# Moving the query, key and weight transposes of the attention branch from TensorE to DMA, and moving the GLA constants into rotating work tiles

A Trainium2 kernel in Tile, reviewed for correctness before it was run.

## The reference

~~~python
import jax, jax.numpy as jnp
from jax import lax
import numpy as np
D_MODEL = 2048
BATCH = 1
SEQ = 512
DEPTH = 2
D_MIX = D_MODEL
CONV_W = D_MIX // 4
CONV_K = 3
SB_HEADS = 8
SB_HD = 128
SB_W = SB_HEADS * SB_HD
SB_BLOCK = 128
GLA_HEADS = 4
GLA_W = D_MIX - CONV_W - SB_W
GLA_DV = GLA_W // GLA_HEADS
GLA_DK = GLA_DV // 2
GLA_LR = 16
GLA_TAU = 16.0
GLA_CHUNK = 64
EPS = 1e-6
IN_SPLITS = (CONV_W,) * 4 + (SB_W,) * 4 + (GLA_HEADS * GLA_DK,) * 2 + (GLA_W,) * 2 + (GLA_LR,)
N_IN = sum(IN_SPLITS)
kernel_name = "hybrid_conv_stickbreak_gla_parallel"
def _rmsnorm(x, g):
    xf = x.astype(jnp.float32)
    y = xf * lax.rsqrt(jnp.mean(xf * xf, axis=-1, keepdims=True) + EPS)
    return y * g.astype(jnp.float32)
def _short_conv(h, b_gate, c_gate, w, bias):
    u = c_gate * h
    y = lax.conv_general_dilated(
        u, w[:, None, :], window_strides=(1,), padding=[(CONV_K - 1, 0)],
        dimension_numbers=("NWC", "WIO", "NWC"), feature_group_count=CONV_W)
    return b_gate.astype(jnp.float32) * (y + bias).astype(jnp.float32)
def _stick_breaking(q, k, v):
    b, s, nh, hd = q.shape
    qh = q.transpose(0, 2, 1, 3) * (hd ** -0.5)
    kh = k.transpose(0, 2, 1, 3)
    vh = v.transpose(0, 2, 1, 3)
    kpos = jnp.arange(s)
    def block(i):
        start = i * SB_BLOCK
        qb = lax.dynamic_slice_in_dim(qh, start, SB_BLOCK, axis=2)
        z = jnp.einsum("bhqd,bhkd->bhqk", qb, kh)
        qpos = start + jnp.arange(SB_BLOCK)
        mask = kpos[None, :] < qpos[:, None]
        log_keep = jnp.where(mask, jax.nn.log_sigmoid(-z), 0.0)
        later = lax.cumsum(log_keep, axis=3, reverse=True) - log_keep
        w = jnp.where(mask, jnp.exp(jax.nn.log_sigmoid(z) + later), 0.0)
        return jnp.einsum("bhqk,bhkd->bhqd", w, vh)
    out = lax.map(block, jnp.arange(s // SB_BLOCK))
    return out.transpose(1, 0, 3, 2, 4).reshape(b, s, nh * hd)
def _gla(q, k, v, g):
    b, s, nh, dk = q.shape
    dv = v.shape[-1]
    nc = s // GLA_CHUNK
    q = q * (dk ** -0.5)
    def to_chunks(t):
        return t.reshape(b, nc, GLA_CHUNK, nh, t.shape[-1]).transpose(1, 0, 3, 2, 4)
    causal = jnp.tril(jnp.ones((GLA_CHUNK, GLA_CHUNK), dtype=bool))[:, :, None]
    def step(state, inp):
        qc, kc, vc, gc = inp
        cum = jnp.cumsum(gc, axis=2)
        o_inter = jnp.einsum("bhck,bhkv->bhcv", qc * jnp.exp(cum), state)
        diff = cum[:, :, :, None, :] - cum[:, :, None, :, :]
        decay = jnp.where(causal, jnp.exp(jnp.minimum(diff, 0.0)), 0.0)
        att = jnp.einsum("bhtk,bhsk,bhtsk->bhts", qc, kc, decay)
        o_intra = jnp.einsum("bhts,bhsv->bhtv", att, vc)
        last = cum[:, :, -1:, :]
        k_dec = kc * jnp.exp(last - cum)
        new_state = state * jnp.exp(last[:, :, 0, :, None]) + jnp.einsum("bhsk,bhsv->bhkv", k_dec, vc)
        return new_state, o_inter + o_intra
    init = jnp.zeros((b, nh, dk, dv), jnp.float32)
    _, o = lax.scan(step, init, (to_chunks(q), to_chunks(k), to_chunks(v), to_chunks(g)))
    return o.transpose(1, 0, 3, 2, 4).reshape(b, s, nh, dv)
def _layer(x, norm_g, w_in, conv_w, conv_b, sb_qn_g, sb_kn_g, gla_w_up, gla_b_up, gla_on_g, w_out):
    b, s, _ = x.shape
    h = _rmsnorm(x, norm_g).astype(x.dtype)
    proj = h @ w_in
    split_points = np.cumsum(IN_SPLITS)[:-1].tolist()
    (cv_h, cv_b, cv_c, cv_g,
     sb_q, sb_k, sb_v, sb_g,
     gl_q, gl_k, gl_v, gl_g, gl_lr) = jnp.split(proj, split_points, axis=-1)
    f32 = jnp.float32
    y_conv = _short_conv(cv_h, cv_b, cv_c, conv_w, conv_b) * jax.nn.silu(cv_g.astype(f32))
    q = _rmsnorm(sb_q.reshape(b, s, SB_HEADS, SB_HD), sb_qn_g)
    k = _rmsnorm(sb_k.reshape(b, s, SB_HEADS, SB_HD), sb_kn_g)
    v = sb_v.reshape(b, s, SB_HEADS, SB_HD).astype(f32)
    y_sb = _stick_breaking(q, k, v) * jax.nn.silu(sb_g.astype(f32))
    g = jax.nn.log_sigmoid((gl_lr @ gla_w_up + gla_b_up).astype(f32)) / GLA_TAU
    o = _gla(gl_q.reshape(b, s, GLA_HEADS, GLA_DK).astype(f32),
             gl_k.reshape(b, s, GLA_HEADS, GLA_DK).astype(f32),
             gl_v.reshape(b, s, GLA_HEADS, GLA_DV).astype(f32),
             g.reshape(b, s, GLA_HEADS, GLA_DK))
    y_gla = _rmsnorm(o, gla_on_g).reshape(b, s, GLA_W) * jax.nn.silu(gl_g.astype(f32))
    mix = jnp.concatenate([y_conv, y_sb, y_gla], axis=-1).astype(x.dtype)
    return x + mix @ w_out
def setup_inputs(seed: int = 0) -> dict:
    key = jax.random.key(seed)
    ks = jax.random.split(key, 12)
    f32 = jnp.float32
    n = lambda k, shape: jax.random.normal(k, shape, f32)
    x = n(ks[0], (BATCH, SEQ, D_MODEL))
    norm_g = 1.0 + 0.02 * n(ks[1], (DEPTH, D_MODEL))
    w_in = n(ks[2], (DEPTH, D_MODEL, N_IN)) * D_MODEL ** -0.5
    conv_w = n(ks[3], (DEPTH, CONV_K, CONV_W)) * CONV_K ** -0.5
    conv_b = 0.02 * n(ks[4], (DEPTH, CONV_W))
    sb_qn_g = 1.0 + 0.02 * n(ks[5], (DEPTH, SB_HD))
    sb_kn_g = 1.0 + 0.02 * n(ks[6], (DEPTH, SB_HD))
    gla_w_up = n(ks[7], (DEPTH, GLA_LR, GLA_HEADS * GLA_DK)) * GLA_LR ** -0.5
    gla_b_up = 0.02 * n(ks[8], (DEPTH, GLA_HEADS * GLA_DK))
    gla_on_g = 1.0 + 0.02 * n(ks[9], (DEPTH, GLA_DV))
    w_out = n(ks[10], (DEPTH, D_MIX, D_MODEL)) * (D_MIX ** -0.5) * 0.5
    return {"x": x, "norm_g": norm_g, "w_in": w_in, "conv_w": conv_w, "conv_b": conv_b,
            "sb_qn_g": sb_qn_g, "sb_kn_g": sb_kn_g, "gla_w_up": gla_w_up, "gla_b_up": gla_b_up,
            "gla_on_g": gla_on_g, "w_out": w_out}
def reference(x, norm_g, w_in, conv_w, conv_b, sb_qn_g, sb_kn_g, gla_w_up, gla_b_up, gla_on_g, w_out):
    h = x
    for l in range(DEPTH):
        h = _layer(h, norm_g[l], w_in[l], conv_w[l], conv_b[l], sb_qn_g[l], sb_kn_g[l],
                   gla_w_up[l], gla_b_up[l], gla_on_g[l], w_out[l])
    return h
_drawn_inputs = setup_inputs
def setup_inputs(seed=0):
    import zlib
    import numpy as np
    out = dict(_drawn_inputs(seed))
    spreads = {}
    factors = {'norm_g': 4.135,
     'conv_b': 26.472,
     'sb_qn_g': 35.278,
     'sb_kn_g': 35.661,
     'gla_b_up': 63.602,
     'gla_on_g': 64.0}
    for name, (base, spread) in spreads.items():
        noise = np.random.default_rng([zlib.crc32(name.encode()), seed]).standard_normal(out[name].shape)
        drawn = base * np.exp(spread * noise) if base else spread * noise
        out[name] = __import__('jax').numpy.asarray(drawn.astype(out[name].dtype))
    for name, factor in factors.items():
        out[name] = (out[name] * factor).astype(out[name].dtype)
    return out
~~~

## The kernel before

This version passed the check below.

Parts that the change does not touch are left out, as marked.

~~~python
import concourse.bass as bass
import concourse.tile as tile
from concourse import bass_isa, mybir
from concourse._compat import with_exitstack
F32 = mybir.dt.float32
F16 = mybir.dt.float16
BF16 = mybir.dt.bfloat16
I32 = mybir.dt.int32
U8 = mybir.dt.uint8
AF = mybir.ActivationFunctionType
ALU = mybir.AluOpType
AX = mybir.AxisListType
LNEXP = "natural_log_exp_and_others"
PSUM = bass.MemoryType.PSUM
DRAM = bass.MemoryType.DRAM
P = 128
EPS = 1e-6
TAU = 16.0
XBITS = 8.0
RED = bass_isa.ReduceOp
CV_H, CV_B, CV_C, CV_G = 0, 512, 1024, 1536
SB_Q, SB_K, SB_V, SB_G = 2048, 3072, 4096, 5120
GL_Q, GL_K, GL_V, GL_G, GL_LR = 6144, 6400, 6656, 7168, 7680
CHUNKS = ((((3, 0), (2, 512)), ((0, 0, 256), (1, 256, 256), (2, 512, 256), (3, 768, 128))),
          (((0, 0), (1, 128)), ((0, 0, 256), (1, 256, 128))))
@with_exitstack
def hybrid_trunk(ctx, tc, x, norm_g, w_in, conv_w, conv_b, sb_qn_g, sb_kn_g,
                 gla_w_up, gla_b_up, gla_on_g, w_out, out):
    nc = tc.nc
    V, S, G, T = nc.vector, nc.scalar, nc.gpsimd, nc.tensor
    depth, D = norm_g.shape
    seq = x.shape[1]
    KT = D // P
    NT = seq // P
    HK = KT // 2
    GW = 256
    LR = 16
    GX = GW + LR
    NG = D // GW
    const = ctx.enter_context(tc.tile_pool(name="const", bufs=1))
    stage = ctx.enter_context(tc.tile_pool(name="stage", bufs=3))
    wpool = ctx.enter_context(tc.tile_pool(name="wpool", bufs=3))
    big = ctx.enter_context(tc.tile_pool(name="big", bufs=4))
    work = ctx.enter_context(tc.tile_pool(name="work", bufs=2))
    small = ctx.enter_context(tc.tile_pool(name="small", bufs=2))
    psp = ctx.enter_context(tc.tile_pool(name="psp", bufs=3, space=PSUM))
    psz = ctx.enter_context(tc.tile_pool(name="psz", bufs=2, space=PSUM))
    psm = ctx.enter_context(tc.tile_pool(name="psm", bufs=1, space=PSUM))
    dram = ctx.enter_context(tc.tile_pool(name="dram", bufs=1, space=DRAM))
# ... lines 50 to 53 left out
    def sm(n, tag, bufs=None):
        return small.tile([P, n], F32, tag=tag, name=nm(tag), bufs=bufs)
    def wk(shape, tag, bufs=None, dt=F32):
        return work.tile(shape, dt, tag=tag, name=nm(tag), bufs=bufs)
    def newbig(tag, shape, dt):
        return big.tile(shape, dt, tag="big", name=nm(tag))
    def bank(pool, tag):
        return pool.tile([P, 512], F32, tag=tag, name=nm("ps" + tag))
    def bank2():
        return psz.tile([P, 2, 512], F32, tag="z", name=nm("psz"))
    S.preload_act_table_set(LNEXP)
    xin = x.rearrange("b s d -> (b s) d")
    xs = dram.tile([seq, D], F32, tag="xs", name="xs")
    xt = [newbig("x", [P, 2, D], F32) for _ in range(2)]
    def xload(t):
        nc.sync.dma_start(xt[t // 2][:, t % 2, :], xin[t * P:(t + 1) * P, :])
    grow = wk([4, D // 4], "e")
    nc.sync.dma_start(grow, norm_g[0].rearrange("(r c) -> r c", r=4))
    ngr = const.tile([P, depth, KT], F32, tag="ngr", name="ngr")
    S.dma_start(ngr, norm_g.rearrange("l (p k) -> p l k", k=KT))
# ... lines 74 to 76 left out
    ones = const.tile([P, 1], F32, tag="ones", name="ones")
    V.memset(ones, 1.0)
    epst = const.tile([P, 1], F32, tag="epst", name="epst")
    V.memset(epst, EPS)
    colno = wk([P, P], "gy", 1)
    V.tensor_tensor_scan(colno, ones.to_broadcast([P, P]), ones.to_broadcast([P, P]), -1.0, ALU.mult, ALU.add)
    parno = wk([P, 32], "raw", 1)
    V.transpose(parno, colno[:, :32])
    for q in range(1, 4):
# ... lines 86 to 88 left out
    ident = const.tile([P, P], F32, tag="ident", name="ident")
    V.tensor_scalar(ident, colno, pno, None, ALU.is_equal)
    LEV = [64, 32, 16, 8, 4, 2, 1, 0]
    masks = const.tile([P, len(LEV), P], U8, tag="masks", name="masks")
    def make_masks():
        bits = wk([P, 2, P], "e", dt=I32)
        V.tensor_copy(bits[:, 0, :], colno)
        V.tensor_copy(bits[:, 1, :], pno.to_broadcast([P, P]))
        V.tensor_tensor(bits[:, 0, :], bits[:, 0, :], bits[:, 1, :], ALU.bitwise_xor)
        far = bits[:, 1, :].bitcast(F32)
        V.tensor_copy(far, bits[:, 0, :])
        V.tensor_scalar(bits[:, 1, :], bits[:, 1, :], 0x7F800000, None, ALU.bitwise_and)
        for li, h in enumerate(LEV):
            V.tensor_scalar(masks[:, li, :], far, float(h), None, ALU.is_equal)
    avg = const.tile([P, P], F32, tag="avg", name="avg")
    G.memset(avg, 1.0 / P)
    lrT = const.tile([P, seq], F32, tag="lrT", name="lrT")
    G.memset(lrT, 0.0)
    wup = const.tile([P, depth, 256], F32, tag="wup", name="wup")
    G.memset(wup, 0.0)
    attd = const.tile([P, NT, 2, P], F32, tag="attd", name="attd")
    att16 = [const.tile([P, NT, 2, P], F16, tag=f"att{i}", name=f"att{i}") for i in range(2)]
    HT = P // 2
    src16 = [[const.tile([P, seq], F16, tag=f"src{b}{i}", name=f"src{b}{i}") for i in range(2)] for b in range(2)]
    tgt16 = [[const.tile([P, NT, 2, HT], F16, tag=f"tgt{b}{i}", name=f"tgt{b}{i}") for i in range(2)] for b in range(2)]
    G.memset(attd, 0.0)
    def gains(l):
        gb = [wk([P, D // 2], "g") for _ in range(2)]
        for h in range(2):
            S.dma_start(gb[h], norm_g[l, h * (D // 2):(h + 1) * (D // 2)].partition_broadcast(P))
        return gb
    NP = depth * (12 + 4 + 1 + 1 + 2 + 1)
    prow = wk([NP, P], "e")
    base = {}
    rows = []
    r = 0
    for nm_, ap, n in (
        ("cw", conv_w.rearrange("l j (k c) -> (l j k) c", c=P), depth * 12),
        ("cb", conv_b.rearrange("l (k c) -> (l k) c", c=P), depth * 4),
        ("qn", sb_qn_g, depth),
        ("kn", sb_kn_g, depth),
        ("bu", gla_b_up.rearrange("l (k c) -> (l k) c", c=P), depth * 2),
        ("on", gla_on_g, depth),
    ):
        rows.append((prow[r:r + n, :], ap))
        base[nm_] = r
        r += n
    rows.append((wup[:LR], gla_w_up.rearrange("l r c -> r l c")))
    par = const.tile([P, NP], F32, tag="par", name="par")
    def pcol(k, i):
        return par[:, base[k] + i:base[k] + i + 1]
    def allmax(src, n, tag):
        gm = sm(n, tag + "gm")
        G.partition_all_reduce(gm, src, P, RED.absmax)
        return gm
    def pow2(dst, m, lift, tag):
        c = sm(dst.shape[-1], tag + "pc")
        V.tensor_scalar(c, m, 2.0 ** -90, None, ALU.max)
        V.tensor_scalar(c.bitcast(I32), c.bitcast(I32), 0x7F800000, None, ALU.bitwise_and)
        V.tensor_scalar(dst, c, 2.0 ** lift, None, ALU.mult)
    def rsqrt(dst, src, scale, n, tag):
        r0 = sm(n, tag + "r0")
        S.activation(r0, src, AF.Ln, scale=scale, bias=epst)
        S.activation(r0, r0, AF.Exp, scale=-0.5)
        m = sm(n, tag + "rm")
        V.tensor_scalar(m, src, scale, EPS, ALU.mult, ALU.add)
        t = sm(n, tag + "rt")
        V.scalar_tensor_tensor(t, r0, -0.5, r0, ALU.mult, ALU.mult)
        V.tensor_tensor(t, t, m, ALU.mult)
        V.scalar_tensor_tensor(dst, t, 1.5, r0, ALU.add, ALU.mult)
    xun = const.tile([P, depth], F32, tag="xun", name="xun")
    kg = const.tile([P, depth], F32, tag="kg", name="kg")
    zun = const.tile([P, depth], F32, tag="zun", name="zun")
    nzun = const.tile([P, depth], F32, tag="nzun", name="nzun")
    nbu = const.tile([P, depth, 2], F32, tag="nbu", name="nbu")
    onmax = const.tile([P, depth], F32, tag="onmax", name="onmax")
    gmx = sm(depth, "gmx")
    V.tensor_reduce(gmx, ngr, AX.X, ALU.max, apply_absolute_value=True)
    gps = bank(psm, "m")
    T.transpose(gps[:depth, :P], gmx, ident)
    gtop = sm(depth + 1, "gtop")
    V.tensor_reduce(gtop[:depth, depth:], gps[:depth, :P], AX.X, ALU.max)
    V.tensor_scalar(gtop[:depth, :depth], ident[:depth, :depth], gtop[:depth, depth:], None, ALU.mult)
    T.matmul(gps[:, P:P + depth], ones[:depth].to_broadcast([depth, P]), gtop[:depth, :depth], start=True, stop=True)
    pow2(xun, gps[:, P:P + depth], -XBITS, "x")
    xsc = const.tile([P, depth], F32, tag="xsc", name="xsc")
    V.tensor_scalar(xsc.bitcast(I32), xun.bitcast(I32), -1.0, float(254 << 23), ALU.mult, ALU.add)
    gb = []
    sel = sm(4, "sel")[:4]
    V.tensor_scalar(sel, ident[:4, :4], xsc[:4, 0:1], None, ALU.mult)
    def spread(h):
        ps = bank2()
        for i in range(2):
            r = 2 * h + i
            T.matmul(ps[:, i, :], sel[:, r:r + 1].to_broadcast([4, P]), grow, start=True, stop=True)
        gb.append(wk([P, D // 2], "g"))
        S.activation(gb[h], ps.rearrange("p a c -> p (a c)"), AF.Copy)
    identb = const.tile([P, P], BF16, tag="identb", name="identb")
    V.tensor_copy(identb, ident)
    negi = wk([P, P], "ga", dt=F16)
    V.tensor_scalar(negi, ident, -1.0, None, ALU.mult)
    cmask = const.tile([P, P], BF16, tag="cmask", name="cmask")
    V.tensor_scalar(cmask, colno, pno, -1e30, ALU.is_ge, ALU.mult)
    def layer_consts():
        pps = bank(psm, "m")
        T.transpose(pps[:, :NP], prow, ident[:NP, :NP])
        V.tensor_copy(par, pps[:, :NP])
        for l in range(depth):
            V.tensor_reduce(onmax[:, l:l + 1], pcol("on", l), AX.X, ALU.max, apply_absolute_value=True)
            V.tensor_scalar(onmax[:, l:l + 1], onmax[:, l:l + 1], float(P) ** 0.5, None, ALU.mult)
            gq = sm(2, "kg")
            V.scalar_tensor_tensor(gq[:, 0:1], pcol("qn", l), float(P) ** -0.5, pcol("kn", l), ALU.mult, ALU.mult)
            V.tensor_scalar(gq[:, 1:2], allmax(gq[:, 0:1], 1, "k"), 2.0 ** -20, None, ALU.max)
            pow2(zun[:, l:l + 1], gq[:, 1:2], -20.0, "k")
            V.tensor_scalar(nzun[:, l:l + 1], zun[:, l:l + 1], -1.0, None, ALU.mult)
            V.reciprocal(gq[:, 1:2], zun[:, l:l + 1])
            V.tensor_scalar(kg[:, l:l + 1], gq[:, 0:1], gq[:, 1:2], 2.0 ** -10, ALU.mult, ALU.mult)
            V.tensor_scalar(nbu[:, l, :], par[:, base["bu"] + 2 * l:base["bu"] + 2 * l + 2], -1.0, None, ALU.mult)
    specs = []
    for l in range(depth):
        for cols in ([(GL_V, GW)], [(GL_V + GW, GW), (GL_LR, LR)], [(GL_Q, GW)], [(GL_K, GW)],
                     [(GL_G, GW)], [(GL_G + GW, GW)]):
            specs.append((l, w_in, cols))
        conv = [[(l, w_in, [(c0 + j * GW, GW)]) for c0 in (CV_H, CV_C, CV_G, CV_B)] for j in range(2)]
        specs += conv[0]
        for j in range(4):
            for c0 in (SB_V, SB_G, SB_Q, SB_K):
                specs.append((l, w_in, [(c0 + j * GW, GW)]))
        specs += conv[1]
        for gi in range(NG):
            specs.append((l, w_out, [(gi * GW, GW)]))
    ratio = {}
    loaded = {}
    cursor = [0]
    def load(i):
        if i < 3:
            load_(i)
        else:
            with tc.high_priority():
                load_(i)
    staged, peak, scales = {}, {}, {}
    def fetch(i):
        l, src, cols = specs[i]
        staged[i] = st = []
        for h in range(2):
            s_ = stage.tile([P, HK, GX], F32, tag="st", name=nm("st"))
            o = 0
            for c0, w in cols:
                nc.sync.dma_start(
                    s_[:, :, o:o + w],
                    src[l, h * HK * P:(h + 1) * HK * P, c0:c0 + w].rearrange("(k p) n -> p k n", p=P))
                o += w
            st.append(s_)
# ... lines 242 to 269 left out
    def whi(i, h):
        n = sum(c[1] for c in specs[i][2])
        wh = wpool.tile([P, HK, GX], F16, tag="wh", name=nm("wh"))
        wl = wpool.tile([P, HK, GX], F16, tag="wl", name=nm("wl"))
# ... lines 274 to 320 left out
    xps = {}
    def xhigh(t, h, dst):
        xv = xt[t // 2][:, t % 2, :]
        xps[t, h] = ps = bank2().rearrange("p a (k c) -> p (a k) c", c=P)
# ... lines 325 to 328 left out
        S.activation(dst[0][:, t, h * HK:(h + 1) * HK, :], ps, AF.Copy)
    def xlow(t, h, dst, on_pe):
        ps = xps.pop((t, h))
        xh, xl = (a[:, t, h * HK:(h + 1) * HK, :] for a in dst)
# ... lines 333 to 337 left out
        S.activation(xl, ps, AF.Copy)
    def xprep(l, t, dst):
        xnorm(l, t)
        for h in range(2):
# ... lines 342 to 402 left out
    for l in range(depth):
# ... lines 404 to 448 left out
        def gate(ps, u, mx=None):
            g = wk([P, 2, seq], "g")
            for c in range(2):
                y = wk([P, seq], "gy", 1)
                S.activation(y, ps[c], AF.Copy, scale=u)
                a = wk([P, seq], "ga")
                S.activation(a, y, AF.Abs)
                S.activation(a, a, AF.Exp, scale=-1.0)
                S.activation(a, a, AF.Ln, bias=1.0)
                V.scalar_tensor_tensor(a, y, 0.0, a, ALU.min, ALU.subtract)
                S.activation(a, a, AF.Exp)
                V.tensor_tensor(g[:, c, :], y, a, ALU.mult)
            if mx is not None:
                V.tensor_reduce(mx, g, AX.XY, ALU.max, apply_absolute_value=True)
            return g
        mix = halves("m")
        mh, ml = mix
        pmix = sm(8, "pmix")
        def mixscale(j, m, tag, top=11.0):
            pow2(pmix[:, j:j + 1], m, -top, tag)
            s_ = sm(1, tag + "smix")
            V.reciprocal(s_, pmix[:, j:j + 1])
            return s_
        def mixsplit(k, y, s_, t0=0):
            y3 = y.rearrange("p (t c) -> p t c", c=P)
            ts_ = slice(t0, t0 + y3.shape[1])
            S.activation(mh[:, ts_, k, :], y3, AF.Copy, scale=s_)
            V.scalar_tensor_tensor(ml[:, ts_, k, :], y3, s_, mh[:, ts_, k, :], ALU.mult, ALU.subtract)
        gv = [wk([P, 2, NT, GW], "v", dt=F16) for _ in range(2)]
        gu = sm(2, "gu")
        def split_v(v, t, o):
            S.activation(v[:, 0, t, :], o, AF.Copy, scale=2.0 ** -20)
            V.scalar_tensor_tensor(v[:, 1, t, :], o, 2.0 ** -20, v[:, 0, t, :], ALU.mult, ALU.subtract)
        for t, o, u in project_by_token(xh, xl, GW):
            split_v(gv[0], t, o[:, :GW])
        if l == 0:
            layer_consts()
        V.tensor_scalar(gu[:, 0:1], u, 2.0 ** 41, None, ALU.mult)
        tp = bank(psm, "m")
        for t, o, u in project_by_token(xh, xl, GX):
            split_v(gv[1], t, o[:, :GW])
            lr = sm(LR, "lr")
            V.tensor_scalar(lr, o[:, GW:GX], u, None, ALU.mult)
            T.transpose(tp[:LR, t * P:(t + 1) * P], lr, ident)
        V.tensor_scalar(gu[:, 1:2], u, 2.0 ** 41, None, ALU.mult)
        V.tensor_copy(lrT[:LR, :], tp[:LR, :])
        Pc = wk([P, 2, seq], "raw", 1)
        for p in range(2):
            gp = bank(psm, "m")
            T.matmul(gp, wup[:, l, p * P:(p + 1) * P], lrT, start=True, stop=True)
            bcol = par[:, base["bu"] + 2 * l + p:base["bu"] + 2 * l + p + 1]
            a = wk([P, seq], "ga")
            S.activation(a, gp, AF.Abs, bias=bcol)
            S.activation(a, a, AF.Exp, scale=-1.0)
            S.activation(a, a, AF.Ln, bias=1.0)
            r_ = wk([P, seq], "gy", 1)
            S.activation(r_, gp, AF.Relu, bias=nbu[:, l, p:p + 1], scale=-1.0)
            V.tensor_tensor(a, a, r_, ALU.add)
            for t in range(NT):
                ts_ = slice(t * P, (t + 1) * P)
                V.tensor_tensor_scan(Pc[:, p, ts_], ones.to_broadcast([P, P]), a[:, ts_], 0.0, ALU.mult, ALU.add)
        nT = sm(2 * NT, "nT").rearrange("p (a t) -> p a t", a=2)
        V.tensor_scalar(nT, Pc.rearrange("p a (t c) -> p a t c", c=P)[:, :, :, P - 1], -1.0 / TAU, None, ALU.mult)
        nT01 = sm(2, "nT01")
        V.tensor_tensor(nT01, nT[:, :, 0], nT[:, :, 1], ALU.add)
        qk = []
        qku = []
        for tag in ("qT", "kT"):
            ps, u = project_cols()
            mx = sm(2, tag + "mx")
# ... lines 519 to 526 left out
            V.reciprocal(s_, p2)
            o = wk([P, 2, seq], tag)
            for c in range(2):
                S.activation(o[:, c, :], ps[c], AF.Copy, scale=s_)
            qk.append(o)
            un = sm(1, tag + "un")
            V.tensor_tensor(un, p2, u, ALU.mult)
            qku.append(un)
        gq, gk = qk
        att_u = sm(1, "attu")
        V.tensor_scalar(att_u, qku[0], qku[1], 0.125, ALU.mult, ALU.mult)
        V.tensor_scalar(gu, gu, att_u, None, ALU.mult)
        gg, gsc = [], []
        for p in range(2):
            ps, u = project_cols()
            gmx = sm(1, "ggm")
            gg.append(gate(ps, u, gmx))
            m = sm(1, "gb")
            V.tensor_tensor(m, gmx, onmax[:, l:l + 1], ALU.mult)
            gsc.append(mixscale(6 + p, m, "g"))
        def split_src(e, dst, b):
            hi, lo = (dst(a) for a in src16[b])
            S.activation(hi, e, AF.Copy)
            V.tensor_tensor(lo, e, hi, ALU.subtract)
        def split_tgt(e, b):
            for hh in range(2):
                hs = slice(hh * HT, (hh + 1) * HT)
                eh = e[hs].rearrange("p (g c) -> p g c", c=HT)
                hi, lo = (a[hs, :, hh, :] for a in tgt16[b])
                S.activation(hi, eh, AF.Copy)
                V.tensor_tensor(lo, eh, hi, ALU.subtract)
        def mm3(o, sb, ss, tb, g0, g1):
            for i, (a, b) in enumerate(((0, 0), (0, 1), (1, 0))):
                T.matmul(o, src16[sb][a][:, ss], tgt16[tb][b][:, g0:g1].rearrange("p g h c -> p (g h c)"),
                         start=i == 0, stop=i == 2)
        tsl = [slice(t * P, (t + 1) * P) for t in range(NT)]
        for p in range(2):
            Pp, q_, k_ = Pc[:, p, :], gq[:, p, :], gk[:, p, :]
            for li, h in enumerate(LEV[:-1]):
                b = li % 2
                e = wk([P, 2, seq // 2], "e")
                def sides(a):
                    a4 = a.rearrange("p (b s j) -> p b s j", s=2, j=h)
                    return a4[:, :, 0, :], a4[:, :, 1, :]
                (P0, P1), (k0, _), (_, q1) = sides(Pp), sides(k_), sides(q_)
                e0, e1 = (e[:, i, :].rearrange("p (b j) -> p b j", j=h) for i in range(2))
                if h > 1:
                    ref = P0[:, :, h - 1:h].to_broadcast([P, seq // (2 * h), h])
                    V.tensor_tensor(e0, P0, ref, ALU.subtract)
                    V.tensor_tensor(e1, ref, P1, ALU.subtract)
                    S.activation(e, e, AF.Exp, scale=1.0 / TAU)
                    V.scalar_tensor_tensor(e0, e0, 1.0, k0, ALU.min, ALU.mult)
                    split_src(e0, lambda a: sides(a)[0], b)
                else:
                    V.tensor_tensor(e1, P0, P1, ALU.subtract)
                    S.activation(e[:, 1, :], e[:, 1, :], AF.Exp, scale=1.0 / TAU)
                    split_src(k_, lambda a: a, b)
                V.scalar_tensor_tensor(e1, e1, 1.0, q1, ALU.min, ALU.mult)
                split_tgt(e[:, 1, :], b)
                aps = bank2()[:, 0, :]
                for t in range(NT):
                    mm3(aps[:, tsl[t]], b, tsl[t], b, t, t + 1)
                V.copy_predicated(
                    attd.rearrange("p t h (b s j) -> p (t h) b s j", s=2, j=h)[:, :, :, 1, :],
                    masks[:, li, :].rearrange("p (o b s j) -> p o b s j", o=1, s=2, j=h)[:, :, :, 1, :].to_broadcast(
                        [P, 2 * NT, HT // h, h]),
                    aps.rearrange("p (t b j) -> p t b j", t=2 * NT, j=h))
            aps = bank2()
            for b in range(2):
                split_tgt(q_[:, b * 256:(b + 1) * 256], b)
                for t in range(2):
                    mm3(aps[:, b, t * 256:(t + 1) * 256], 0, tsl[2 * b + t], b, 2 * t, 2 * t + 2)
            for t in range(NT):
                V.copy_predicated(attd[:, t].rearrange("p h (g c) -> p g h c", g=2),
                                  masks[:, len(LEV) - 1, :].rearrange("p (g o c) -> p g o c", o=1, g=2).to_broadcast(
                                      [P, 2, 2, HT]),
                                  aps[:, t // 2, (t % 2) * 256:(t % 2 + 1) * 256].rearrange(
                                      "p (g h c) -> p g h c", g=2, h=2))
            for two, bias in ((0, (nT[:, p, 0:1], None, nT[:, p, 2:3], None)),
# ... lines 606 to 616 left out
                split_tgt(e[:, 1, :], two)
            for i in range(NT):
                S.activation(att16[0][:, i], attd[:, i], AF.Copy, scale=2.0 ** -21)
                V.scalar_tensor_tensor(att16[1][:, i], attd[:, i], 2.0 ** -21, att16[0][:, i], ALU.mult, ALU.subtract)
            ax = [wk([P, 2, 512], tag, dt=F16) for tag in ("za", "za", "e")]
            aps = bank2()
            mm3(aps[:, 0, :256], 0, tsl[0], 0, 0, 2)
            mm3(aps[:, 0, 256:], 0, tsl[1], 0, 2, 4)
            mm3(aps[:, 1, :], 1, tsl[0], 1, 0, 4)
            aps2 = bank2()
            mm3(aps2[:, 0, :], 1, tsl[1], 1, 0, 4)
            for a, o in zip(ax, (aps[:, 0], aps[:, 1], aps2[:, 0])):
                S.activation(a[:, 0], o, AF.Copy, scale=2.0 ** -21)
                V.scalar_tensor_tensor(a[:, 1], o, 2.0 ** -21, a[:, 0], ALU.mult, ALU.subtract)
            ops2 = bank2()
            for hh in range(2):
                ops_ = ops2[:, hh, :]
                seqmm = [(tsl[t], t, [a[:, t, hh, :] for a in att16]) for t in range(NT)]
                for t, cs, a, g0, g1 in ((0, tsl[1], ax[0], 0, 2), (2, tsl[3], ax[0], 2, 4),
                                         (0, slice(256, 512), ax[1], 0, 4), (1, slice(256, 512), ax[2], 0, 4)):
                    seqmm.append((cs, t, [a[:, i].rearrange("p (g h c) -> p g h c", h=2, c=HT)[:, g0:g1, hh, :]
                                          for i in range(2)]))
                for i, (cs, t, a) in enumerate(seqmm):
                    for n, (vi, ai) in enumerate(((0, 0), (0, 1), (1, 0))):
                        T.matmul(ops_[:, cs], gv[p][:, vi, t, hh * P:(hh + 1) * P], a[ai], start=i == n == 0,
                                 stop=i == len(seqmm) - 1 and n == 2, skip_group_check=True)
            for hh in range(2):
                ops_ = ops2[:, hh, :]
                o_ = wk([P, seq], "za")
                V.tensor_scalar(o_, ops_, gu[:, p:p + 1], None, ALU.mult)
                sq = wk([P, seq], "e")
                S.activation(sq, o_, AF.Square)
                ms = bank(psm, "m")
                T.matmul(ms, avg, sq, start=True, stop=True)
                r_ = wk([P, seq], "e")
                S.activation(r_, ms, AF.Ln, bias=epst)
                S.activation(r_, r_, AF.Exp, scale=-0.5)
                V.tensor_tensor(sq, r_, r_, ALU.mult)
                V.scalar_tensor_tensor(sq, ms, EPS, sq, ALU.add, ALU.mult)
                V.tensor_scalar(sq, sq, -0.5, 1.5, ALU.mult, ALU.add)
                V.tensor_tensor(r_, r_, sq, ALU.mult)
                V.tensor_tensor(o_, o_, r_, ALU.mult)
                V.scalar_tensor_tensor(o_, o_, pcol("on", l), gg[p][:, hh, :], ALU.mult, ALU.mult)
                mixsplit(12 + 2 * p + hh, o_, gsc[p])
        def weight_ratio():
            pmx = allmax(pmix, 8, "r")
# ... lines 663 to 669 left out
        def conv_in(j):
            ps, u = project_cols()
            hb = wk([P, 2, seq], "qT")
            for c in range(2):
                S.activation(hb[:, c, :], ps[c], AF.Copy, scale=u)
            ps, u = project_cols()
            uc = wk([P, 2, seq], "raw", 1) if j else wk([P, 2, seq], "zw")
            for c in range(2):
                V.scalar_tensor_tensor(uc[:, c, :], ps[c], u, hb[:, c, :], ALU.mult, ALU.mult)
            y = wk([P, 2, seq], "kT")
            for c in range(2):
                ch = 2 * j + c
# ... lines 682 to 707 left out
        for j in range(4):
            bm = sm(2, "bm")
            ps, u = project_toks(xh, xl)
            vhl = wk([P, 2, NT, GW], "v", dt=F16)
            vh, vl = vhl[:, 0], vhl[:, 1]
            for b in range(2):
                bs = slice(2 * b, 2 * b + 2)
                v3 = ps[b].rearrange("p (a c) -> p a c", a=2)
                S.activation(vh[:, bs, :], v3, AF.Copy, scale=2.0 ** -20)
                V.scalar_tensor_tensor(vl[:, bs, :], v3, 2.0 ** -20, vh[:, bs, :], ALU.mult, ALU.subtract)
            V.tensor_reduce(bm[:, 0:1], vh, AX.XY, ALU.max, apply_absolute_value=True)
            vu = sm(2, "vu")
            V.tensor_scalar(vu[:, 0:1], u, 2.0 ** 20, None, ALU.mult)
            V.tensor_scalar(vu[:, 1:2], u, 2.0 ** 6, None, ALU.mult)
            ps, u = project_cols()
            g = gate(ps, u, bm[:, 1:2])
            gm = allmax(bm[:, 0:1], 1, "b")
            m = sm(1, "sbm")
            V.scalar_tensor_tensor(m, gm, vu[:, 0:1], bm[:, 1:2], ALU.mult, ALU.mult)
            s_ = mixscale(2 + j, m, "b")
            qkT = []
            for tag, gain in (("qT", 2.0 ** 10), ("kT", kg[:, l:l + 1])):
                ps, u = project_toks(xh, xl)
                sq = sm(8, "qs")
                for t in range(NT):
                    for hh in range(2):
                        jk = wk([P, P], "jk", 1, dt=BF16)
                        o = (t % 2) * GW + hh * P
                        S.activation(jk, ps[t // 2][:, o:o + P], AF.Square, accum_out=sq[:, 2 * t + hh:2 * t + hh + 1])
                u2 = sm(1, "qu2")
                V.tensor_scalar(u2, u, u, 1.0 / P, ALU.mult, ALU.mult)
                rs = sm(8, "qr")
                rsqrt(rs, sq, u2, 8, "q")
                V.tensor_scalar(rs, rs, u, None, ALU.mult)
                raw = wk([P, NT, GW], "raw", 1)
                for b in range(2):
                    V.tensor_tensor(raw[:, 2 * b:2 * b + 2, :].rearrange("p a (h c) -> p (a h) c", c=P),
                                    ps[b].rearrange("p (a c) -> p a c", c=P),
                                    rs[:, 4 * b:4 * b + 4].rearrange("p (a o) -> p a o", o=1).to_broadcast([P, 4, P]),
                                    ALU.mult)
                nT_ = wk([P, 2, 2, seq], tag, dt=F16)
                tp = bank2()
                for hh in range(2):
                    for t in range(NT):
                        T.transpose(tp[:, hh, t * P:(t + 1) * P], raw[:, t, hh * P:(hh + 1) * P], ident)
                S.activation(nT_[:, 0], tp, AF.Copy, scale=gain)
                V.scalar_tensor_tensor(nT_[:, 1], tp, gain, nT_[:, 0], ALU.mult, ALU.subtract)
                qkT.append(nT_)
            qT, kT = qkT
            for hh in range(2):
                for qtiles, regs in CHUNKS:
                    q0 = min(t for t, _ in qtiles)
                    zw = sum(n for _, _, n in regs)
                    z = bank2().rearrange("p a c -> p (a c)")
                    for t, o in qtiles:
                        for i, (a_, b_) in enumerate(((0, 0), (0, 1), (1, 0))):
                            T.matmul(z[:, o:o + (t + 1) * P], qT[:, a_, hh, tsl[t]], kT[:, b_, hh, :(t + 1) * P],
                                     start=i == 0 and o % 512 == 0, stop=False, skip_group_check=True)
                        T.matmul(z[:, o + t * P:o + (t + 1) * P], identb, cmask, start=False, stop=True,
                                 skip_group_check=True)
                    a = wk([P, zw], "za")
                    zs = zun[:, l:l + 1]
                    S.activation(a, z[:, :zw], AF.Abs, scale=zs)
                    S.activation(a, a, AF.Exp, scale=-1.0)
                    S.activation(a, a, AF.Ln, bias=1.0)
                    w = wk([P, zw], "zw")
                    S.activation(w, z[:, :zw], AF.Relu, scale=nzun[:, l:l + 1])
                    V.scalar_tensor_tensor(w, w, -1.0, a, ALU.mult, ALU.subtract)
                    V.scalar_tensor_tensor(a, z[:, :zw], zs, w, ALU.mult, ALU.subtract)
                    for t, o in qtiles:
                        back = a[:, o:o + (t + 1) * P][:, ::-1]
                        V.tensor_tensor_scan(back, ones.to_broadcast([P, (t + 1) * P]), back, 0.0,
                                             ALU.mult, ALU.add)
                    V.tensor_tensor(w[:, :zw - 1], w[:, :zw - 1], a[:, 1:], ALU.subtract)
                    S.activation(w, w, AF.Exp)
                    wT = bank2().rearrange("p a c -> p (a c)")
                    for kt, ko, n in regs:
                        for t, o in qtiles:
                            if t >= kt:
                                c0 = ko + n - (q0 + 2 - t) * P
                                T.transpose(wT[:, c0:c0 + P], w[:, o + kt * P:o + (kt + 1) * P], ident)
                    wh, wl = (wk([P, zw], "w" + c, 1, F16) for c in "hl")
                    S.activation(wh, wT[:, :zw], AF.Copy, scale=2.0 ** 14)
                    V.scalar_tensor_tensor(wl, wT[:, :zw], 2.0 ** 14, wh, ALU.mult, ALU.subtract)
                    op = bank(psm, "m")[:, :2 * P]
                    hs = slice(hh * P, (hh + 1) * P)
                    for i, (kt, ko, n) in enumerate(regs):
                        for a_, b_ in ((vh, wh), (vh, wl), (vl, wh)):
                            T.matmul(op[:, 2 * P - n:], a_[:, kt, hs], b_[:, ko:ko + n], start=i == 0 and b_ is wh and a_ is vh,
                                     stop=i == len(regs) - 1 and a_ is vl, skip_group_check=True)
                    y = wk([P, 2 * P], "e")
                    V.scalar_tensor_tensor(y, op, vu[:, 1:2], g[:, hh, q0 * P:(q0 + 2) * P], ALU.mult, ALU.mult)
                    mixsplit(4 + 2 * j + hh, y, s_, q0)
        conv_out(1, conv_in(1))
        if not last:
            xt = [newbig("x", [P, 2, D], F32) for _ in range(2)]
            ssq = sm(NT * NG, "ssq").rearrange("p (t g) -> p t g", g=NG)
            gb = gains(l + 1)
        res_src = xin if l == 0 else xs
        def finish(gi, t, n, ps, u, rt, ot):
            cs = slice(gi * GW, (gi + 1) * GW)
            dst = ot[:, t:t + n, :] if last else xt[t // 2][:, t % 2:t % 2 + n, cs]
            V.scalar_tensor_tensor(dst, ps.rearrange("p (a c) -> p a c", c=GW)[:, :n, :], u, rt[:, t:t + n, :],
                                   ALU.mult, ALU.add)
            to = out[0] if last else xs
            nc.sync.dma_start(to[t * P:(t + n) * P, cs].rearrange("(t p) c -> p t c", p=P), dst)
            if not last:
                for i in range(n):
                    jk = wk([P, GW], "xjk", 1, dt=BF16)
                    S.activation(jk, dst[:, i, :], AF.Square, accum_out=ssq[:, t + i, gi:gi + 1])
        for gi in range(NG):
            rt = wk([P, NT, GW], "qT")
            S.dma_start(rt, res_src[:, gi * GW:(gi + 1) * GW].rearrange("(t p) c -> p t c", p=P))
            ot = wk([P, NT, GW], "kT") if last else None
            if gi == NG - 1:
                for t, o, u in project_by_token(mh, ml, GW):
                    finish(gi, t, 1, o[:, :GW], u, rt, ot)
                    if not last:
                        with tc.high_priority():
                            xprep(l + 1, t, mix)
            else:
                ps, u = project_toks(mh, ml, (2, 3) if gi < 2 else ())
                for b in range(2):
                    finish(gi, 2 * b, 2, ps[b], u, rt, ot)
_INS = ["x", "norm_g", "w_in", "conv_w", "conv_b", "sb_qn_g", "sb_kn_g",
        "gla_w_up", "gla_b_up", "gla_on_g", "w_out"]
_OUTS = [((1, 512, 2048), "float32")]
def kernel(**inputs):
# ... lines 836 to 842 left out
    for name in _INS:
        a = _np.ascontiguousarray(inputs[name])
        arrays[f"in_{name}_dram"] = a
        args.append(nc.dram_tensor(f"in_{name}_dram", a.shape, _mybir.dt.from_np(a.dtype), kind="ExternalInput").ap())
    for i, (shape, dtype) in enumerate(_OUTS):
        dt = _mybir.dt.from_np(_np.dtype(dtype))
        args.append(nc.dram_tensor(f"out_{i}_dram", shape, dt, kind="ExternalOutput").ap())
    with _tile.TileContext(nc, schedule_with_timeline_sim=True) as tc:
# ... lines 851 to 855 left out
~~~

## The change

The change takes the stick-breaking transposes off TensorE. Normalised q and k and the attention weights are split into fp16 high and low halves first, and `dma_start_transpose` then writes the transposed operands, so PSUM transposes and their evacuations disappear. The key gain becomes a row broadcast over all partitions and is applied before the transpose. To pay for the new SBUF tiles, `attd`, `att16`, `lrT` and `wup` move from the constant pool into tagged work tiles, `avg` shrinks to one broadcast column, and several small tiles get a single buffer.

~~~diff
--- before.py
+++ after.py
@@ -99,20 +99,13 @@
         V.tensor_copy(far, bits[:, 0, :])
         V.tensor_scalar(bits[:, 1, :], bits[:, 1, :], 0x7F800000, None, ALU.bitwise_and)
         for li, h in enumerate(LEV):
             V.tensor_scalar(masks[:, li, :], far, float(h), None, ALU.is_equal)
-    avg = const.tile([P, P], F32, tag="avg", name="avg")
+    avg = const.tile([P, 1], F32, tag="avg", name="avg")
     G.memset(avg, 1.0 / P)
-    lrT = const.tile([P, seq], F32, tag="lrT", name="lrT")
-    G.memset(lrT, 0.0)
-    wup = const.tile([P, depth, 256], F32, tag="wup", name="wup")
-    G.memset(wup, 0.0)
-    attd = const.tile([P, NT, 2, P], F32, tag="attd", name="attd")
-    att16 = [const.tile([P, NT, 2, P], F16, tag=f"att{i}", name=f"att{i}") for i in range(2)]
     HT = P // 2
     src16 = [[const.tile([P, seq], F16, tag=f"src{b}{i}", name=f"src{b}{i}") for i in range(2)] for b in range(2)]
     tgt16 = [[const.tile([P, NT, 2, HT], F16, tag=f"tgt{b}{i}", name=f"tgt{b}{i}") for i in range(2)] for b in range(2)]
-    G.memset(attd, 0.0)
     def gains(l):
         gb = [wk([P, D // 2], "g") for _ in range(2)]
         for h in range(2):
             S.dma_start(gb[h], norm_g[l, h * (D // 2):(h + 1) * (D // 2)].partition_broadcast(P))
@@ -132,9 +125,8 @@
     ):
         rows.append((prow[r:r + n, :], ap))
         base[nm_] = r
         r += n
-    rows.append((wup[:LR], gla_w_up.rearrange("l r c -> r l c")))
     par = const.tile([P, NP], F32, tag="par", name="par")
     def pcol(k, i):
         return par[:, base[k] + i:base[k] + i + 1]
     def allmax(src, n, tag):
@@ -156,26 +148,26 @@
         V.scalar_tensor_tensor(t, r0, -0.5, r0, ALU.mult, ALU.mult)
         V.tensor_tensor(t, t, m, ALU.mult)
         V.scalar_tensor_tensor(dst, t, 1.5, r0, ALU.add, ALU.mult)
     xun = const.tile([P, depth], F32, tag="xun", name="xun")
-    kg = const.tile([P, depth], F32, tag="kg", name="kg")
+    kg = const.tile([P, depth, P], F32, tag="kg", name="kg")
     zun = const.tile([P, depth], F32, tag="zun", name="zun")
     nzun = const.tile([P, depth], F32, tag="nzun", name="nzun")
     nbu = const.tile([P, depth, 2], F32, tag="nbu", name="nbu")
     onmax = const.tile([P, depth], F32, tag="onmax", name="onmax")
-    gmx = sm(depth, "gmx")
+    gmx = sm(depth, "gmx", 1)
     V.tensor_reduce(gmx, ngr, AX.X, ALU.max, apply_absolute_value=True)
     gps = bank(psm, "m")
     T.transpose(gps[:depth, :P], gmx, ident)
-    gtop = sm(depth + 1, "gtop")
+    gtop = sm(depth + 1, "gtop", 1)
     V.tensor_reduce(gtop[:depth, depth:], gps[:depth, :P], AX.X, ALU.max)
     V.tensor_scalar(gtop[:depth, :depth], ident[:depth, :depth], gtop[:depth, depth:], None, ALU.mult)
     T.matmul(gps[:, P:P + depth], ones[:depth].to_broadcast([depth, P]), gtop[:depth, :depth], start=True, stop=True)
     pow2(xun, gps[:, P:P + depth], -XBITS, "x")
     xsc = const.tile([P, depth], F32, tag="xsc", name="xsc")
     V.tensor_scalar(xsc.bitcast(I32), xun.bitcast(I32), -1.0, float(254 << 23), ALU.mult, ALU.add)
     gb = []
-    sel = sm(4, "sel")[:4]
+    sel = sm(4, "sel", 1)[:4]
     V.tensor_scalar(sel, ident[:4, :4], xsc[:4, 0:1], None, ALU.mult)
     def spread(h):
         ps = bank2()
         for i in range(2):
@@ -195,15 +187,19 @@
         V.tensor_copy(par, pps[:, :NP])
         for l in range(depth):
             V.tensor_reduce(onmax[:, l:l + 1], pcol("on", l), AX.X, ALU.max, apply_absolute_value=True)
             V.tensor_scalar(onmax[:, l:l + 1], onmax[:, l:l + 1], float(P) ** 0.5, None, ALU.mult)
-            gq = sm(2, "kg")
+            gq = sm(2, "kg", 1)
             V.scalar_tensor_tensor(gq[:, 0:1], pcol("qn", l), float(P) ** -0.5, pcol("kn", l), ALU.mult, ALU.mult)
             V.tensor_scalar(gq[:, 1:2], allmax(gq[:, 0:1], 1, "k"), 2.0 ** -20, None, ALU.max)
             pow2(zun[:, l:l + 1], gq[:, 1:2], -20.0, "k")
             V.tensor_scalar(nzun[:, l:l + 1], zun[:, l:l + 1], -1.0, None, ALU.mult)
             V.reciprocal(gq[:, 1:2], zun[:, l:l + 1])
-            V.tensor_scalar(kg[:, l:l + 1], gq[:, 0:1], gq[:, 1:2], 2.0 ** -10, ALU.mult, ALU.mult)
+            dg = wk([P, P], "e")
+            V.tensor_scalar(gq[:, 0:1], gq[:, 0:1], gq[:, 1:2], 2.0 ** -10, ALU.mult, ALU.mult)
+            V.tensor_scalar(dg, ident, gq[:, 0:1], None, ALU.mult)
+            T.matmul(pps[:, (l + 1) * P:(l + 2) * P], ones.to_broadcast([P, P]), dg, start=True, stop=True)
+            V.tensor_copy(kg[:, l, :], pps[:, (l + 1) * P:(l + 2) * P])
             V.tensor_scalar(nbu[:, l, :], par[:, base["bu"] + 2 * l:base["bu"] + 2 * l + 2], -1.0, None, ALU.mult)
     specs = []
     for l in range(depth):
         for cols in ([(GL_V, GW)], [(GL_V + GW, GW), (GL_LR, LR)], [(GL_Q, GW)], [(GL_K, GW)],
@@ -484,19 +480,22 @@
         if l == 0:
             layer_consts()
         V.tensor_scalar(gu[:, 0:1], u, 2.0 ** 41, None, ALU.mult)
         tp = bank(psm, "m")
+        wup = wk([LR, 2 * P], "gy", 1)
+        nc.sync.dma_start(wup, gla_w_up[l])
         for t, o, u in project_by_token(xh, xl, GX):
             split_v(gv[1], t, o[:, :GW])
             lr = sm(LR, "lr")
             V.tensor_scalar(lr, o[:, GW:GX], u, None, ALU.mult)
             T.transpose(tp[:LR, t * P:(t + 1) * P], lr, ident)
         V.tensor_scalar(gu[:, 1:2], u, 2.0 ** 41, None, ALU.mult)
-        V.tensor_copy(lrT[:LR, :], tp[:LR, :])
+        lrT = wk([LR, seq], "e")
+        V.tensor_copy(lrT, tp[:LR, :])
         Pc = wk([P, 2, seq], "raw", 1)
         for p in range(2):
             gp = bank(psm, "m")
-            T.matmul(gp, wup[:, l, p * P:(p + 1) * P], lrT, start=True, stop=True)
+            T.matmul(gp, wup[:, p * P:(p + 1) * P], lrT, start=True, stop=True)
             bcol = par[:, base["bu"] + 2 * l + p:base["bu"] + 2 * l + p + 1]
             a = wk([P, seq], "ga")
             S.activation(a, gp, AF.Abs, bias=bcol)
             S.activation(a, a, AF.Exp, scale=-1.0)
@@ -561,8 +560,11 @@
                          start=i == 0, stop=i == 2)
         tsl = [slice(t * P, (t + 1) * P) for t in range(NT)]
         for p in range(2):
             Pp, q_, k_ = Pc[:, p, :], gq[:, p, :], gk[:, p, :]
+            attd = wk([P, NT, 2, P], "zw")
+            G.memset(attd, 0.0)
+            att16 = [wk([P, NT, 2, P], "s" + c, 1, F16) for c in "hl"]
             for li, h in enumerate(LEV[:-1]):
                 b = li % 2
                 e = wk([P, 2, seq // 2], "e")
                 def sides(a):
@@ -646,9 +648,9 @@
                 V.tensor_scalar(o_, ops_, gu[:, p:p + 1], None, ALU.mult)
                 sq = wk([P, seq], "e")
                 S.activation(sq, o_, AF.Square)
                 ms = bank(psm, "m")
-                T.matmul(ms, avg, sq, start=True, stop=True)
+                T.matmul(ms, avg.to_broadcast([P, P]), sq, start=True, stop=True)
                 r_ = wk([P, seq], "e")
                 S.activation(r_, ms, AF.Ln, bias=epst)
                 S.activation(r_, r_, AF.Exp, scale=-0.5)
                 V.tensor_tensor(sq, r_, r_, ALU.mult)
@@ -725,34 +727,40 @@
             m = sm(1, "sbm")
             V.scalar_tensor_tensor(m, gm, vu[:, 0:1], bm[:, 1:2], ALU.mult, ALU.mult)
             s_ = mixscale(2 + j, m, "b")
             qkT = []
-            for tag, gain in (("qT", 2.0 ** 10), ("kT", kg[:, l:l + 1])):
+            for tag, gain in (("qT", None), ("kT", kg[:, l, :])):
                 ps, u = project_toks(xh, xl)
                 sq = sm(8, "qs")
+                raw = wk([P, NT, GW], "raw", 1)
                 for t in range(NT):
                     for hh in range(2):
-                        jk = wk([P, P], "jk", 1, dt=BF16)
                         o = (t % 2) * GW + hh * P
-                        S.activation(jk, ps[t // 2][:, o:o + P], AF.Square, accum_out=sq[:, 2 * t + hh:2 * t + hh + 1])
+                        S.activation(raw[:, t, hh * P:(hh + 1) * P], ps[t // 2][:, o:o + P], AF.Square, accum_out=sq[:, 2 * t + hh:2 * t + hh + 1])
                 u2 = sm(1, "qu2")
                 V.tensor_scalar(u2, u, u, 1.0 / P, ALU.mult, ALU.mult)
                 rs = sm(8, "qr")
                 rsqrt(rs, sq, u2, 8, "q")
                 V.tensor_scalar(rs, rs, u, None, ALU.mult)
-                raw = wk([P, NT, GW], "raw", 1)
-                for b in range(2):
-                    V.tensor_tensor(raw[:, 2 * b:2 * b + 2, :].rearrange("p a (h c) -> p (a h) c", c=P),
-                                    ps[b].rearrange("p (a c) -> p a c", c=P),
-                                    rs[:, 4 * b:4 * b + 4].rearrange("p (a o) -> p a o", o=1).to_broadcast([P, 4, P]),
-                                    ALU.mult)
-                nT_ = wk([P, 2, 2, seq], tag, dt=F16)
-                tp = bank2()
-                for hh in range(2):
+                if gain is None:
+                    for b in range(2):
+                        V.tensor_tensor(raw[:, 2 * b:2 * b + 2, :].rearrange("p a (h c) -> p (a h) c", c=P),
+                                        ps[b].rearrange("p (a c) -> p a c", c=P),
+                                        rs[:, 4 * b:4 * b + 4].rearrange("p (a o) -> p a o", o=1).to_broadcast([P, 4, P]),
+                                        ALU.mult)
+                else:
                     for t in range(NT):
-                        T.transpose(tp[:, hh, t * P:(t + 1) * P], raw[:, t, hh * P:(hh + 1) * P], ident)
-                S.activation(nT_[:, 0], tp, AF.Copy, scale=gain)
-                V.scalar_tensor_tensor(nT_[:, 1], tp, gain, nT_[:, 0], ALU.mult, ALU.subtract)
+                        for hh in range(2):
+                            o = (t % 2) * GW + hh * P
+                            V.scalar_tensor_tensor(raw[:, t, hh * P:(hh + 1) * P], ps[t // 2][:, o:o + P],
+                                                   rs[:, 2 * t + hh:2 * t + hh + 1], gain, ALU.mult, ALU.mult)
+                top = 2.0 ** 10 if gain is None else 1.0
+                hi, lo = (wk([P, NT * GW], "q" + c, 1, F16) for c in "hl")
+                S.activation(hi, raw, AF.Copy, scale=top)
+                V.scalar_tensor_tensor(lo, raw.rearrange("p t c -> p (t c)"), top, hi, ALU.mult, ALU.subtract)
+                nT_ = wk([P, 2, NT, 2, P], tag, dt=F16)
+                for i, part in enumerate((hi, lo)):
+                    nc.sync.dma_start_transpose(nT_[:, i].rearrange("p t h c -> p (t h) c"), part)
                 qkT.append(nT_)
             qT, kT = qkT
             for hh in range(2):
                 for qtiles, regs in CHUNKS:
@@ -760,9 +768,9 @@
                     zw = sum(n for _, _, n in regs)
                     z = bank2().rearrange("p a c -> p (a c)")
                     for t, o in qtiles:
                         for i, (a_, b_) in enumerate(((0, 0), (0, 1), (1, 0))):
-                            T.matmul(z[:, o:o + (t + 1) * P], qT[:, a_, hh, tsl[t]], kT[:, b_, hh, :(t + 1) * P],
+                            T.matmul(z[:, o:o + (t + 1) * P], qT[:, a_, t, hh, :], kT[:, b_, :t + 1, hh, :],
                                      start=i == 0 and o % 512 == 0, stop=False, skip_group_check=True)
                         T.matmul(z[:, o + t * P:o + (t + 1) * P], identb, cmask, start=False, stop=True,
                                  skip_group_check=True)
                     a = wk([P, zw], "za")
@@ -779,22 +787,21 @@
                         V.tensor_tensor_scan(back, ones.to_broadcast([P, (t + 1) * P]), back, 0.0,
                                              ALU.mult, ALU.add)
                     V.tensor_tensor(w[:, :zw - 1], w[:, :zw - 1], a[:, 1:], ALU.subtract)
                     S.activation(w, w, AF.Exp)
-                    wT = bank2().rearrange("p a c -> p (a c)")
-                    for kt, ko, n in regs:
+                    wh, wl = (wk([P, zw], "s" + c, 1, F16) for c in "hl")
+                    S.activation(wh, w, AF.Copy, scale=2.0 ** 14)
+                    V.scalar_tensor_tensor(wl, w, 2.0 ** 14, wh, ALU.mult, ALU.subtract)
+                    th, tl = (wk([P, NT, 2, P], "t" + c, 2, F16) for c in "hl")
+                    for src, dst in ((wh, th), (wl, tl)):
                         for t, o in qtiles:
-                            if t >= kt:
-                                c0 = ko + n - (q0 + 2 - t) * P
-                                T.transpose(wT[:, c0:c0 + P], w[:, o + kt * P:o + (kt + 1) * P], ident)
-                    wh, wl = (wk([P, zw], "w" + c, 1, F16) for c in "hl")
-                    S.activation(wh, wT[:, :zw], AF.Copy, scale=2.0 ** 14)
-                    V.scalar_tensor_tensor(wl, wT[:, :zw], 2.0 ** 14, wh, ALU.mult, ALU.subtract)
+                            nc.sync.dma_start_transpose(dst[:, :t + 1, t - q0, :], src[:, o:o + (t + 1) * P])
                     op = bank(psm, "m")[:, :2 * P]
                     hs = slice(hh * P, (hh + 1) * P)
                     for i, (kt, ko, n) in enumerate(regs):
-                        for a_, b_ in ((vh, wh), (vh, wl), (vl, wh)):
-                            T.matmul(op[:, 2 * P - n:], a_[:, kt, hs], b_[:, ko:ko + n], start=i == 0 and b_ is wh and a_ is vh,
+                        for a_, b_ in ((vh, th), (vh, tl), (vl, th)):
+                            T.matmul(op[:, 2 * P - n:], a_[:, kt, hs], b_[:, kt].rearrange("p a c -> p (a c)")[:, 2 * P - n:],
+                                     start=i == 0 and b_ is th and a_ is vh,
                                      stop=i == len(regs) - 1 and a_ is vl, skip_group_check=True)
                     y = wk([P, 2 * P], "e")
                     V.scalar_tensor_tensor(y, op, vu[:, 1:2], g[:, hh, q0 * P:(q0 + 2) * P], ALU.mult, ALU.mult)
                     mixsplit(4 + 2 * j + hh, y, s_, q0)
@@ -812,9 +819,9 @@
             to = out[0] if last else xs
             nc.sync.dma_start(to[t * P:(t + n) * P, cs].rearrange("(t p) c -> p t c", p=P), dst)
             if not last:
                 for i in range(n):
-                    jk = wk([P, GW], "xjk", 1, dt=BF16)
+                    jk = wk([P, GW], "sh", 1, dt=F16)
                     S.activation(jk, dst[:, i, :], AF.Square, accum_out=ssq[:, t + i, gi:gi + 1])
         for gi in range(NG):
             rt = wk([P, NT, GW], "qT")
             S.dma_start(rt, res_src[:, gi * GW:(gi + 1) * GW].rearrange("(t p) c -> p t c", p=P))
~~~

## The check

The check is the build for the chip, then a run in the instruction-level simulator with its race detector on. The run must end, and the outputs must be finite and agree with the reference within bounds. The ways it can end:

A. it passes
B. a data race: two accesses to the same memory (SBUF, PSUM or DRAM) that nothing orders, a PSUM bank conflict among them
C. a semaphore race: a wait that different increments can meet, or an increment or clear that is not ordered with a wait and can change what the wait sees
D. deadlock or hang: instructions wait on each other for ever, whether the build finds the cycle, the simulator stops, or the run times out
E. NaN or inf turns up in an output or on the way
F. wrong values: finite, but they differ from the reference by more than the check allows
G. a read of memory that was never written or still holds another tile's data, or an access out of bounds
H. the build refuses the kernel: no space, an operand or instruction that the hardware rules do not allow, or a check of the builder such as low-precision accumulation
I. the chip stops the program with an error

## The review, before the run

**Least trusted place: `wup` in the one-slot tag "gy".** The new line is `wup = wk([LR, 2 * P], "gy", 1)`. Its accessors are the load `nc.sync.dma_start(wup, gla_w_up[l])` and the matmuls `T.matmul(gp, wup[:, p * P:(p + 1) * P], lrT, ...)` for p = 0 and p = 1. The slot is therefore free only after the matmul of p = 1.

Inside the same loop, p = 0 allocates `r_ = wk([P, seq], "gy", 1)`. It first writes it with `S.activation(r_, gp, AF.Relu, ...)`. That is the same tag with one buffer, so this write must wait for `wup` to be released.

Matmul(1) could escape by running early only if it had a free bank. Its output is `gp = bank(psm, "m")`, and `psm` has `bufs=1`. The PSUM budget is already full: 3 for `psp`, 2 x 2 for `psz` and 1 for `psm` make 8 banks. Bank "m" is held by gp(0) until its last reader has run, and that reader is the same Relu that writes r_(0).

The waits close into a ring:
- Relu(0) waits for the "gy" slot, held by `wup`.
- `wup` waits for matmul(1).
- matmul(1) waits for bank "m", held by gp(0).
- gp(0) waits for Relu(0).

Reordering cannot break this, because every edge is a data or slot dependency. It is met at l = 0. In the old version `wup` was a constant and only `r_` used "gy" here, so no ring existed. The scheduler should find it while building.

**Other slots.**
- `lrT` in "e" (two buffers) lives until matmul(1). No other "e" tile is needed in that stretch, so it is safe.
- `dg` in "e" is written after `prow` has been transposed, and each one dies at its matmul. Safe.
- `attd` in "zw" has two buffers, and 4096 bytes matches the existing `uc` tile. Safe.
- `att16`, `wh`/`wl` and the junk square share "sh"/"sl" one after another. Each is released without needing a later tile of its tag. Safe.
- `raw` receives the junk squares and is then overwritten. Tile orders the two writes, and only `accum_out` matters.

**PSUM in `layer_consts`.** The gain matmuls write columns 128:256 and 256:384 of a 512-column bank. `par` was copied from columns 0:42 earlier. Their `start=True` clears written bits, not data, as the Trainium skill's page "PSUM — Partial Sum Buffer" states. Safe.

**Layouts.**
- `ones.T @ diag(gain)` gives the gain along the free axis in every partition, which suits `kg[:, l, :]` as the second tensor operand.
- Columns of `part` are ordered (t, h, c), so the eight blocks land in `nT_[:, i, t, h, :]`, matching `qT[:, a_, t, hh, :]`.
- For weights, `dst[:, :t + 1, t - q0, :]` with the slice `2 * P - n:` reads only written blocks. With kt = 3 and n = 128 it reads t = 3 alone. In the second chunk, kt = 1 reads t = 1 alone.
- Contracting over 16 rows instead of 128 zero-padded rows gives the same sum.

**DMA transposes.** All are fp16 with 128 partitions into SBUF, and all are issued from `nc.sync`. That meets the Trainium skill's rules in "DMA: Bandwidth & Descriptors", and one issuing stream avoids transpose corruption.

**Remaining build risks.** `S.activation(hi, raw, ...)` pairs a [128,1024] output with a [128,4,256] input, which a shape check could refuse. SBUF is close: about 17.4 KB per partition is added against about 17.2 KB freed.

**Numerics.** The scales and hi/lo splits are unchanged in size. q stays near 2^10 times its normalised value, inside fp16 range.

Chances: A 4%, B 1%, C 0.5%, D 84%, E 0.5%, F 2%, G 1.5%, H 6%, I 0.5%.

Forecast: D

## The result

The version deadlocked.

~~~text
DeadlockException: Deadlock detected!
Tile psm_122_928 (needed by I-929, InstMatmult from kernel.py::497) is waiting for a slot of tag 'm' of pool 'psm' (bufs=1); all of that tag's slots are held by psm_119_915.
Tile gy_121_921 (needed by I-922, InstActivation from kernel.py::504) is waiting for a slot of tag 'gy' of pool 'work' (bufs=1); all of that tag's slots are held by gy_95_665.
Tile wh_209_1417 (needed by I-1419, InstActivation from kernel.py::271) is waiting for a slot of tag 'wh' of pool 'wpool' (bufs=3); all of that tag's slots are held by wh_183_1258, wh_185_1262, wh_207_1413.
Tile psp_212_1422 (needed by I-1447, InstMatmult from kernel.py::413) is waiting for a slot of tag 'p' of pool 'psp' (bufs=3); all of that tag's slots are held by psp_187_1266, psp_188_1267, psp_211_1421.
Tile st_306_2383 (needed by I-2384, InstDMACopy from kernel.py::233) is waiting for a slot of tag 'st' of pool 'stage' (bufs=3); all of that tag's slots are held by st_199_1395, st_290_2254, st_291_2256.
If the tiles on a line above must be live at the same time, raise bufs= for their tag or give some of them another tag.
  line 857, in kernel: with _tile.TileContext(nc, schedule_with_timeline_sim=True) as tc:
~~~

## The repair

A later version passed the same check. Against the failing version:

~~~diff
--- before.py
+++ after.py
@@ -475,19 +475,19 @@
         def split_v(v, t, o):
             S.activation(v[:, 0, t, :], o, AF.Copy, scale=2.0 ** -20)
             V.scalar_tensor_tensor(v[:, 1, t, :], o, 2.0 ** -20, v[:, 0, t, :], ALU.mult, ALU.subtract)
         for t, o, u in project_by_token(xh, xl, GW):
             split_v(gv[0], t, o[:, :GW])
         if l == 0:
             layer_consts()
         V.tensor_scalar(gu[:, 0:1], u, 2.0 ** 41, None, ALU.mult)
         tp = bank(psm, "m")
-        wup = wk([LR, 2 * P], "gy", 1)
+        wup = wk([LR, 2 * P], "ga")
         nc.sync.dma_start(wup, gla_w_up[l])
         for t, o, u in project_by_token(xh, xl, GX):
             split_v(gv[1], t, o[:, :GW])
             lr = sm(LR, "lr")
             V.tensor_scalar(lr, o[:, GW:GX], u, None, ALU.mult)
             T.transpose(tp[:LR, t * P:(t + 1) * P], lr, ident)
         V.tensor_scalar(gu[:, 1:2], u, 2.0 ** 41, None, ALU.mult)
         lrT = wk([LR, seq], "e")
         V.tensor_copy(lrT, tp[:LR, :])
~~~

## Why

**The fault.** `wup = wk([LR, 2 * P], "gy", 1)` puts the GLA up-projection weights into a tag with one slot. The loop that reads them takes a tile of the same tag, `r_ = wk([P, seq], "gy", 1)`, in each trip. In the old kernel `wup` was a constant, so only `r_` used that slot here.

**Code order.**
1. `nc.sync.dma_start(wup, gla_w_up[l])` takes the "gy" slot.
2. Trip p = 0: `gp = bank(psm, "m")` is written by the first matmul. The Abs activation reads it, and `S.activation(r_, gp, AF.Relu, ...)` is its last reader. That Relu is also the first write of `r_`.
3. Trip p = 1: a new `gp` is written by the second matmul, the last reader of `wup`.

**Matching the message.** Counting from the hunk header, line 497 is the `gp` matmul and line 504 the Relu. The numbers fit trip by trip:
- `psm_119_915` is `gp` of p = 0. After it come its matmul (916), tile `a` (917) and Abs, Exp and Ln (918 to 920).
- `gy_121_921` is `r_` of p = 0, and I-922 its Relu. The add and four scans are 923 to 927.
- `psm_122_928` is `gp` of p = 1, and I-929 its matmul.
- `gy_95_665` comes earlier in code order and is `wup`, the only "gy" tile in the printed code between `colno` and the first `r_`. No gate tile precedes it, so this is l = 0.

**The ring.** I-922 comes first in the code and needs the "gy" slot held by `wup`. `wup` is released only after I-929. I-929 comes later and needs bank "m", held by `psm_119_915`. That bank is released only after I-922. Each of the two waits for the other, and both tags have one slot, so no reordering helps.

**The other lines.** The waits on `wh`, `psp` and `st` have higher instruction numbers, and the ring closes without them. They fit work that ran ahead and stalled. `gate` begins by writing a "gy" tile `y` from a bank that its projection returned, and tiles of one tag are first written in code order, so `y` queues behind `r_`. Undrained banks would then stall projections, weight splits and loads. Much of that code is left out above, so the exact chain is not settled.

**The repair.** One line changes: `wup = wk([LR, 2 * P], "ga")`. It cures the ring.
- `r_` of p = 0 no longer waits for `wup`. The Relu runs, bank "m" is freed, and the second matmul runs and releases `wup`.
- "ga" has the pool's two buffers. `wup` holds one and `a` of p = 0 takes the other. `a` of p = 1 is first written after the second matmul, the last reader of `wup`, so it needs no third slot.

Everything else stayed as it was: the DMA transposes, `kg` as a row, `attd` and `att16` in work tiles, `lrT` in "e". With that one line changed the version passed, so none of them caused a failure. Raising `bufs` for "gy" to 2, as the message suggests, would also break the ring, but only if SBUF, which the review found close, has room for the extra slot; not run.

## On a chip

The build stops before there is a program, so nothing reaches a chip. The conflict is still one of real storage: without the wait, `r_` of the first trip would overwrite weights that the second matmul has yet to read. This rests on the code and the tool message.

## The review in hindsight

The forecast and its cause were right. The deciding step was to take the lifetime of `wup` to its last reader, the matmul of p = 1, and then list what else takes "gy" before that point. Asking next whether that matmul could run early led to the single "m" bank and to the Relu as its last reader, which closed the ring.

One suspicion was left open. The review thought a shape check might refuse `S.activation(hi, raw, ...)`, with a flat output and a three-dimensional input. The repaired version keeps that line and passed, so that risk was not real. The SBUF totals were rounded and close, and the passing run settles that they fit.

## What to carry to other kernels

When a constant moves into a rotating tag, follow it to its last reader and list every tile of that tag first written before then. If the tag has no slot to spare for such a tile, check whether the last reader depends on it, also through slots of other pools. Here the second half of the ring was a single PSUM bank whose last reader was the blocked write. In a deadlock message with several lines, look for the lines that wait on each other; the rest may be work queued behind them.
